# A change to a kernel

A Trainium2 kernel in raw Bass. Each change is traced through the code before it is run; then its result is given, and at the end why.

## The inputs

From the reference program:

~~~python
D_MODEL = 1024
BATCH = 1
SEQ = 512
DEPTH = 2
HEAD_DIM = 64
BLOCK = 128
EPS = 1e-6
FOX_HEADS = 4
MLA_HEADS = 4
MLA_Q_RANK = 256
MLA_KV_RANK = 128
MLA_NOPE_DIM = 64
MLA_ROPE_DIM = 32
MLA_V_DIM = 64
ROPE_THETA = 10000.0
SWA_HEADS = 4
SWA_KV_HEADS = 2
WINDOW = 128
DSA_HEADS = 4
DSA_IDX_HEADS = 8
DSA_IDX_DIM = 32
DSA_TOPK_MAX = 256
N_ALIBI = SWA_HEADS + DSA_HEADS
N_EXPERTS = 16
N_GROUPS = 4
EXPERTS_PER_GROUP = N_EXPERTS // N_GROUPS
TOP_K_EXPERTS = 2
D_EXPERT = 256
IN_SIZES = (
    FOX_HEADS * HEAD_DIM, FOX_HEADS * HEAD_DIM, FOX_HEADS * HEAD_DIM, FOX_HEADS,
    MLA_Q_RANK, MLA_KV_RANK, MLA_ROPE_DIM,
    SWA_HEADS * HEAD_DIM, SWA_KV_HEADS * HEAD_DIM, SWA_KV_HEADS * HEAD_DIM,
    DSA_HEADS * HEAD_DIM, HEAD_DIM, HEAD_DIM,
    DSA_IDX_HEADS * DSA_IDX_DIM, DSA_IDX_DIM, DSA_IDX_HEADS,
)
N_IN = sum(IN_SIZES)
D_MIX = FOX_HEADS * HEAD_DIM + MLA_HEADS * MLA_V_DIM + SWA_HEADS * HEAD_DIM + DSA_HEADS * HEAD_DIM
def setup_inputs(seed: int = 0) -> dict:
    key = jax.random.key(seed)
    ks = jax.random.split(key, 24)
    f32 = jnp.float32
    nrm = lambda k, shape, s: jax.random.normal(k, shape, f32) * s
    D = D_MODEL
    return {
        'x': nrm(ks[0], (BATCH, SEQ, D), 1.0),
        'c': nrm(ks[1], (BATCH, D), 1.0),
        'w_ada': nrm(ks[2], (DEPTH, D, 6 * D), 0.5 * D ** -0.5),
        'b_ada': nrm(ks[3], (DEPTH, 6 * D), 0.02),
        'g_norm1': 1.0 + nrm(ks[4], (DEPTH, D), 0.02),
        'w_in': nrm(ks[5], (DEPTH, D, N_IN), D ** -0.5),
        'b_forget': 1.0 + nrm(ks[6], (DEPTH, FOX_HEADS), 0.1),
        'g_q_mla': 1.0 + nrm(ks[7], (DEPTH, MLA_Q_RANK), 0.02),
        'w_q_up': nrm(ks[8], (DEPTH, MLA_Q_RANK, MLA_HEADS * (MLA_NOPE_DIM + MLA_ROPE_DIM)), MLA_Q_RANK ** -0.5),
        'g_kv_mla': 1.0 + nrm(ks[9], (DEPTH, MLA_KV_RANK), 0.02),
        'w_kv_up': nrm(ks[10], (DEPTH, MLA_KV_RANK, MLA_HEADS * (MLA_NOPE_DIM + MLA_V_DIM)), MLA_KV_RANK ** -0.5),
        'sinks': nrm(ks[11], (DEPTH, SWA_HEADS), 0.5),
        'w_out': nrm(ks[12], (DEPTH, D_MIX, D), D_MIX ** -0.5),
        'g_norm2': 1.0 + nrm(ks[13], (DEPTH, D), 0.02),
        'w_router': nrm(ks[14], (D, N_EXPERTS), D ** -0.5),
        'b_router': nrm(ks[15], (N_EXPERTS,), 0.01),
        'w_gate': nrm(ks[16], (DEPTH, N_EXPERTS, D, D_EXPERT), D ** -0.5),
        'w_up': nrm(ks[17], (DEPTH, N_EXPERTS, D, D_EXPERT), D ** -0.5),
        'w_down': nrm(ks[18], (DEPTH, N_EXPERTS, D_EXPERT, D), D_EXPERT ** -0.5),
        'g_final': 1.0 + nrm(ks[19], (D,), 0.02),
    }
def setup_inputs(seed=0):
    import zlib
    import numpy as np
    out = dict(_drawn_inputs(seed))
    spreads = {}
    factors = {'g_norm1': 2.819,
     'b_forget': 3.225,
     'g_q_mla': 8.0,
     'g_kv_mla': 4.598,
     'g_final': 8.053,
     'sinks': 8.0}
    for name, (base, spread) in spreads.items():
        noise = np.random.default_rng([zlib.crc32(name.encode()), seed]).standard_normal(out[name].shape)
        drawn = base * np.exp(spread * noise) if base else spread * noise
        out[name] = __import__('jax').numpy.asarray(drawn.astype(out[name].dtype))
    for name, factor in factors.items():
        out[name] = (out[name] * factor).astype(out[name].dtype)
    return out
~~~

## The kernel

This version passes the check below. Parts that the changes do not touch are left out, as marked.

~~~python
import concourse.bass as bass
from concourse import mybir
import numpy as np
F32 = mybir.dt.float32
I32 = mybir.dt.int32
ALU = mybir.AluOpType
ACT = mybir.ActivationFunctionType
AX = mybir.AxisListType
P = 128
SEQ, D, DEPTH = 512, 1024, 2
TT = SEQ // P
KT = D // P
HD = 64
HEADS = 4
NE, NG, FE = 16, 4, 256
EPS = 1e-6
IDX_HEADS, IDX_DIM, TOPK = 8, 32, 128
NOPE, ROPE = 64, 32
QR, KVR = 256, 128
NEG = -1e30
TAKEN = -3e38
BIG = 3e38
SIZES = [256, 256, 256, 4, 256, 128, 32, 256, 128, 128, 256, 64, 64, 256, 32, 8]
NAMES = ["aq", "ak", "av", "af", "bcq", "bckv", "bkr", "cq", "ck", "cv", "dq", "dk", "dv", "dqi", "dki", "dwi"]
OFF = {n: int(sum(SIZES[:i])) for i, n in enumerate(NAMES)}
N_IN = sum(SIZES)
CHUNKS = [("dq", 384), ("dqi", 296), ("bcq", 384), ("aq", 384), ("ak2", 388), ("cq", 384), ("cv", 128)]
CHUNK_AT = [OFF["dq"], OFF["dqi"], OFF["bcq"], OFF["aq"], OFF["aq"] + 384, OFF["cq"], OFF["cv"]]
SLOTS, SLOT = 2, 8 * 388
ADA = 256
ADA_SLOT = KT * ADA
OWN, NEXT = 4 * D // ADA, 2 * D // ADA
MODS = OWN + NEXT
MAX_TILES = NE + 8
OTHERS = MAX_TILES - NE
GROUPS = "ABCD"
UNITS = [(g, i, h) for g in GROUPS for i in range(TT) for h in range(HEADS)]
WITH_UNITS = 12
STEPS = [(j, k) for j in range(WITH_UNITS, OWN) for k in range(KT)]
STEP_AT = {u: STEPS[len(STEPS) * u // len(UNITS):len(STEPS) * (u + 1) // len(UNITS)] for u in range(len(UNITS))}
MOD_AT = {next(u for u in range(len(UNITS)) if (j, KT - 1) in STEP_AT[u]) + 2: j for j in range(WITH_UNITS, OWN - 1)}
def keys(g, i):
    if g == "C":
        return (0, P) if i == 0 else ((i - 1) * P, 2 * P)
    return 0, P * (i + 1)
def idx_jobs(i):
    return [(("idx", i, h), "act") for h in range(IDX_HEADS)]
def mod_jobs(*chunks):
    return [(("mod", j), "dve") for j in chunks]
def h2_jobs(i):
    return [(("h2", i, 0), "act"), (("h2", i, 1), "dve")]
# ... lines 52 to 96 left out
def constants():
# ... lines 98 to 105 left out
    cos = np.tile(np.cos(ang), (8, 1))
    sin = np.tile(np.concatenate([-np.sin(ang), np.sin(ang)]), (4, 1))
    pos = np.arange(SEQ, dtype=np.float64)
    slopes = 2.0 ** (-np.arange(1, 9, dtype=np.float64))
    rows = np.zeros((2, 4 + 2 + 4 + 1 + 4 + 4, SEQ))
    for n, s in enumerate(slopes):
        at = n if n < 4 else 6 + n - 4
        rows[0, at] = -8 * s * pos
        rows[1, at] = 8 * s
    for at in (4, 5, 10):
        rows[0, at] = 1
        rows[1, at] = pos
# ... lines 118 to 123 left out
def trunk(nc, x_in, c_in, w_ada, b_ada, g_norm1, w_in, b_forget, g_q_mla, w_q_up, g_kv_mla, w_kv_up, sinks,
          w_out, g_norm2, w_router, b_router, w_gate, w_up, w_down, g_final,
          k_causal, k_window, k_cos, k_sin, k_rows, k_ident, k_route, k_zero, out):
    def sb(name, *shape):
        return nc.alloc_sbuf_tensor(name, [P, *shape], F32)
# ... lines 129 to 132 left out
    qA, kA = sb("qA", 4, SEQ), sb("kA", 4, SEQ)
    qB, kB = sb("qB", 4, SEQ), sb("kB", 4, SEQ)
    qC, kC = sb("qC", 4, SEQ), sb("kC", 2, SEQ)
    qD, kD = sb("qD", 4, SEQ), sb("kD", SEQ)
# ... lines 137 to 170 left out
    iota, before, token = route[:, 0:P], route[:, P:2 * P], route[:, 2 * P:2 * P + TT]
    ints = nc.alloc_sbuf_tensor("ints", [P, 128], I32)
# ... lines 173 to 188 left out
    rq, rk = gtB[:, 0:512], gtB[:, 512:1024]
    first_acc = tring[:, :, :].rearrange("p a n -> p (a n)").rearrange("p (j n) -> p j n", j=NEXT)
    vdT, kiwiT = tring[:, 2, :], tring[:, 3, :]
    score = tring[:, 0, :]
    relu = [pring[:, 0, :], pring[:, 1, :], pring[:, 2, :]]
    fg = [kB[0:4, n, :] for n in range(4)]
    tflat = tring[:, :, :].rearrange("p a n -> p (a n)")
    pflat = pring[:, :, :].rearrange("p a n -> p (a n)")
# ... lines 197 to 201 left out
    tiny = qi[:, 1, 400:512]
    vcf = vC[:, :, :].rearrange("p i n -> p (i n)")
    in_slot = tflat[:, 0:8 * P].rearrange("p (n s) -> p n s", n=8)
    in_tile = vcf[:, 0:8 * MAX_TILES].rearrange("p (n s) -> p n s", n=8)
    xg, ysb = [tok[:, s, :] for s in range(2)], [tok[:, 2 + s, :] for s in range(2)]
    xgT = [hT[:, 2 * s:2 * s + 2, :].rearrange("p a n -> p (a n)") for s in range(2)]
    sg = [tflat[:, D + 256 * s:D + 256 * (s + 1)] for s in range(2)]
    hid = [tflat[:, D + 512 + 256 * s:D + 512 + 256 * (s + 1)] for s in range(2)]
    norm_rows2 = nc.dram_tensor("norm_rows2", [SEQ, D], F32, kind="Internal").ap()
    y_rows = nc.dram_tensor("y_rows", [MAX_TILES * P, D], F32, kind="Internal").ap()
    banks = [nc.alloc_psum_tensor(f"bank{n}", [P, 512], F32) for n in range(8)]
    sem = nc.alloc_semaphore
    consts_landed, consts_set = sem("consts_landed"), sem("consts_set")
    layer_passed = sem("layer_passed")
    layer_end, layer_go, stored = sem("layer_end"), sem("layer_go"), sem("stored")
    c_landed, c_ready, next_ready, first_bias_ready = sem("c_landed"), sem("c_ready"), sem("next_ready"), sem("first_bias_ready")
    first_ada_landed, first_bada_landed = [sem(f"first_ada_landed{n}") for n in range(4)], sem("first_bada_landed")
    first_small_landed = sem("first_small_landed")
    first_used, first_filled, first_turned, first_mod = sem("first_used"), sem("first_filled"), sem("first_turned"), sem("first_mod")
    first_step, first_squares, first_root = sem("first_step"), sem("first_squares"), sem("first_root")
    first_rows, first_scaled = sem("first_rows"), sem("first_scaled")
    fin_rows = sem("fin_rows")
    small_landed, nsink_ready = sem("small_landed"), sem("nsink_ready")
    ada_landed, ada_used = [sem(f"ada_landed{n}") for n in range(2)], sem("ada_used")
    win_landed = [sem(f"win_landed{n}") for n in range(len(CHUNKS))]
    rope_landed, wout_landed = sem("rope_landed"), sem("wout_landed")
    psum_filled, act_drained, dve_drained = sem("psum_filled"), sem("act_drained"), sem("dve_drained")
    dve_step, act_step = sem("dve_step"), sem("act_step")
    squares_ready, root_ready, xhat_ready = sem("squares_ready"), sem("root_ready"), sem("xhat_ready")
    relu_used, topk_done = sem("relu_used"), sem("topk_done")
    cq_squared, latents_ready, krope_ready = sem("cq_squared"), sem("latents_ready"), sem("krope_ready")
# ... lines 233 to 248 left out
    sp_passed, pool_passed, dve_passed, pe_passed = [sem(f"{e}_passed") for e in ("sp", "pool", "dve", "pe")]
# ... lines 250 to 256 left out
    for name, engine in jobs:
        count[engine] += 1
        ordinal[name] = count[engine]
    RING = 6
    def bank(name):
        return banks[index[name] % RING]
    def wait_filled(eng, name):
        eng.wait_ge(psum_filled, index[name] + 1)
    def wait_drained(eng, name):
        eng.wait_ge(act_drained if drainer[name] == "act" else dve_drained, ordinal[name])
    def wait_bank(pe, name):
        if index[name] >= RING:
            wait_drained(pe, jobs[index[name] - RING][0])
    def slot(n, cols):
        at = (n % SLOTS) * SLOT
        return wbuf[:, at:at + KT * cols].rearrange("p (k n) -> p k n", k=KT)
    def ada_slot(j):
        at = KT * D + (j % 2) * ADA_SLOT
        return wbuf[:, at:at + ADA_SLOT].rearrange("p (k n) -> p k n", k=KT)
    def first_slot(j):
        if j % 4 < 2:
            return ada_slot(j % 4)
        return (qB, kB)[j % 4 - 2][:, :, :].rearrange("p h n -> p (h n)").rearrange("p (k n) -> p k n", k=KT)
    def mod_col(j):
        return (2 * D // P + j * (ADA // P)) % 48
    wo = wbuf[:, 0:KT * D].rearrange("p (k n) -> p k n", k=KT)
    def expert(s):
        b = s * 6144
        return (wbuf[:, b:b + 2048].rearrange("p (k f) -> p k f", k=KT),
                wbuf[:, b + 2048:b + 4096].rearrange("p (k f) -> p k f", k=KT),
                wbuf[:, b + 4096:b + 6144].rearrange("p (k n) -> p k n", k=2))
    chunk_last_job = ["kvD", "kiwi", "ckv", ("kA", 0), ("vA", 3), "kC", "vC"]
    last_unit = len(UNITS) - 1
    def pairs_of(eng):
        eng.wait_ge(routed, 1)
        return eng.value_load(pairs_i[0:1, 0:1], min_val=NE // 2, max_val=MAX_TILES // 2)
    CONSTS, SMALLS = 13, 19 + 2 + 1
    totals = {small_landed: SMALLS * 16, ada_used: MODS,
              ada_landed[0]: MODS // 2 * 16, ada_landed[1]: MODS // 2 * 16,
              rope_landed: 32, wout_landed: 16,
              psum_filled: len(jobs), act_drained: count["act"], dve_drained: count["dve"],
              squares_ready: 2 * TT, root_ready: 2 * TT, xhat_ready: TT, relu_used: 3 * IDX_HEADS, topk_done: 3,
              cq_squared: 3, latents_ready: 1, krope_ready: 2, qrope_ready: 1, scales_ready: 2, nsink_ready: 1,
              forget_ready: 2, forget_landed: 8 * 16, softplus_ready: 1,
              probs_ready: len(UNITS), o_filled: len(UNITS) // HEADS, o_drained: len(UNITS) // HEADS,
              diag_ready: 2, x_added: 2 * TT, gates_ready: 1, rows2_ready: TT,
              rows2_stored: 16 * TT, y_cleared: 16 * OTHERS, chosen: 1, onehots_ready: 1, routed: 1, combined: 2 * TT}
    for landed in choice_landed:
        totals[landed] = 32
    def pair_totals(pairs):
        return {gu_landed[0]: pairs * 32, gu_landed[1]: pairs * 32, d_landed[0]: pairs * 16, d_landed[1]: pairs * 16,
                idx_ready: pairs * 2, xg_landed[0]: pairs * 16, xg_landed[1]: pairs * 16, xt_filled: pairs * 4,
                xt_act: pairs * 2 + 2, xt_dve: pairs * 2 + 2, gu_filled: pairs * 2, silu_ready: pairs * 2,
                hidden_ready: pairs * 2 + 2, down_filled: pairs * 4 + 4, y_taken: pairs * 4 + 8,
                y_stored[0]: pairs * 16 + 16, y_stored[1]: pairs * 16 + 16}
    for landed in win_landed[1:]:
        totals[landed] = 16
    with nc.Block() as block:
        @block.gpsimd
        def _(pool):
            nc.gpsimd.memset(ones[:, :], 1.0).then_inc(consts_set, 1)
            nc.gpsimd.memset(epsc, EPS).then_inc(consts_set, 1)
            nc.gpsimd.memset(onec, 1.0).then_inc(consts_set, 1)
            with pool.Fori(0, DEPTH) as l:
                pool.sem_inc(xt_act, 2)
                pool.sem_inc(xt_dve, 2)
                pool.sem_inc(y_taken, 8)
                pool.sem_inc(hidden_ready, 2)
                pool.sem_inc(down_filled, 4)
                pool.sem_inc(y_stored[0], 16)
                pool.sem_inc(y_stored[1], 16)
                for m, name in enumerate([("cq", 0), ("cq", 1), "ckv"]):
                    wait_drained(pool, name)
                    src = cqT[:, m, :] if m < 2 else ckvT
                    nc.gpsimd.tensor_tensor(sqT[:, m, :], src, src, ALU.mult).then_inc(cq_squared, 1)
                wait_drained(pool, "kr")
                pool.wait_ge(rope_landed, 32)
                nc.gpsimd.tensor_tensor(krT[0:32, :], krT[0:32, :], cosT[0:32, :], ALU.mult).then_inc(krope_ready, 1)
                nc.gpsimd.tensor_tensor(krS[0:32, :], krS[0:32, :], sinT[0:32, :], ALU.mult).then_inc(krope_ready, 1)
                pool.wait_ge(rows2_stored, 16 * TT)
                wait_drained(pool, "inv")
                pairs = pairs_of(pool)
                with pool.Fori(0, pairs) as pair:
                    for s in range(2):
                        t = pair * 2 + s
                        pool.wait_ge(xt_act, t + 1)
                        pool.wait_ge(xt_dve, t + 1)
                        nc.gpsimd.tensor_copy(gather_idx[s], token_of[:, bass.ds(t, 1)]).then_inc(idx_ready, 1)
                        pool.wait_ge(idx_ready, t + 1)
                        pool.sem_inc(pool_passed, 1)
# ... lines 347 to 352 left out
                for i in range(TT):
                    for c, dst in enumerate((tok[:, i, :], hT[:, 2 * i:2 * i + 2, :].rearrange("p a n -> p (a n)"))):
                        pool.indirect_dma_start(dst, None, y_rows,
                                                bass.IndirectOffsetOnAxis(ap=row_of[:, c * TT + i:c * TT + i + 1], axis=0))\
# ... lines 357 to 367 left out
        def _(act):
            step = [0]
            def link(ins):
                step[0] += 1
                ins.then_inc(act_step, 1)
                act.wait_ge(act_step, step[0])
            def norm_root(i, squares, roots, n):
                nc.scalar.activation(tok[:, i, :], x[:, i, :], ACT.Square, accum_out=ss[:, i:i + 1]).then_inc(squares, 1)
                act.wait_ge(squares, n)
                nc.scalar.activation(rstd[:, i:i + 1], ss[:, i:i + 1], ACT.Sqrt, bias=epsc, scale=1.0 / D).then_inc(roots, 1)
            def drain(name, *moves):
                wait_filled(act, name)
                for dst, src in moves:
                    last = nc.scalar.activation(dst, src, ACT.Copy)
                last.then_inc(act_drained, 1)
            def drain_pair(name, dst, m):
                b = bank(name)
                drain(name, (dst[0:64, 2 * m, :], b[0:64, :]), (dst[0:64, 2 * m + 1, :], b[64:128, :]))
            act.wait_ge(c_landed, 16)
            nc.scalar.activation(cact, cT, ACT.Silu).then_inc(c_ready, 1)
            act.wait_ge(consts_landed, CONSTS * 16)
            act.wait_ge(consts_set, 3)
            for i in range(TT):
                norm_root(i, first_squares, first_root, i + 1)
            act.wait_ge(first_small_landed, SMALLS * 16)
            act.wait_ge(first_scaled, 1)
            with act.Fori(0, DEPTH) as l:
# ... lines 395 to 406 left out
                def relus(i):
                    for h in range(IDX_HEADS):
                        n = (i - 1) * IDX_HEADS + h
                        wait_filled(act, ("idx", i, h))
                        if n >= 3:
                            act.wait_ge(relu_used, n - 2)
                        w = P * (i + 1)
                        nc.scalar.activation(relu[n % 3][:, 0:w], bank(("idx", i, h))[:, 0:w], ACT.Relu)\
                            .then_inc(act_drained, 1)
# ... lines 416 to 435 left out
                for name, dst, r in (("ssq", rq, QR), ("ssk", rk, KVR)):
                    wait_filled(act, name)
                    nc.scalar.activation(dst, bank(name)[:, :], ACT.Sqrt, bias=epsc, scale=1.0 / r).then_inc(act_drained, 1)
                for m in range(2):
                    drain_pair(("qC", m), qC, m)
# ... lines 441 to 450 left out
                def exps(u):
                    g, i, h = UNITS[u]
                    n = keys(g, i)[1] + (g == "C")
                    t = tring[:, u % 4, 0:n]
                    wait_drained(act, ("S", u))
                    nc.scalar.activation(t, t, ACT.Exp, bias=nmax[:, u:u + 1], scale=-1.0,
                                         accum_out=sums[:, u:u + 1]).then_inc(probs_ready, 1)
# ... lines 458 to 467 left out
                def spread(name):
                    for m in range(2):
                        drain((name, m), (gtB[:, m * 512:(m + 1) * 512], bank((name, m))[:, :]))
                def modulate2(dst, src, k):
                    return nc.scalar.activation(dst, src, ACT.Identity, bias=modT[:, 24 + k:25 + k],
                                                scale=scaleT[:, 8 + k:9 + k])
                def h2_half(i):
                    wait_filled(act, ("h2", i, 0))
                    for k in range(4):
                        last = modulate2(hT[:, k, i * P:(i + 1) * P], bank(("h2", i, 0))[:, k * P:(k + 1) * P], k)
                    last.then_inc(act_drained, 1)
                act.wait_ge(scales_ready, 1)
                def router(i):
                    wait_filled(act, ("router", i))
                    nc.scalar.activation(rout[:, 0, i * NE:(i + 1) * NE], bank(("router", i))[:, 0:NE], ACT.Sigmoid)\
                        .then_inc(act_drained, 1)
# ... lines 484 to 513 left out
        def _(dve):
            step = [0]
            def link(ins):
                step[0] += 1
                ins.then_inc(dve_step, 1)
                dve.wait_ge(dve_step, step[0])
            def norm_rows(i, roots, n, after, ready):
                dve.wait_ge(roots, n)
                after(nc.vector.reciprocal(rstd[:, i:i + 1], rstd[:, i:i + 1]))
                nc.vector.tensor_scalar(tok[:, i, :], x[:, i, :], rstd[:, i:i + 1], None, ALU.mult).then_inc(ready, 1)
            def first_link(ins):
                first[0] += 1
                ins.then_inc(first_step, 1)
                dve.wait_ge(first_step, first[0])
            first = [0]
            def scale1(ready):
                nc.vector.scalar_tensor_tensor(out=scaleT[:, 0:8], in0=modT[:, 8:16], scalar=1.0, in1=vecT[:, 0:8],
                                               op0=ALU.add, op1=ALU.mult).then_inc(ready, 1)
            def ada_step(out, slot, k):
                if k == 0:
                    return nc.vector.tensor_scalar(out, slot[:, 0, :], cact[:, 0:1], None, ALU.mult)
                return nc.vector.scalar_tensor_tensor(out=out, in0=slot[:, k, :], scalar=cact[:, k:k + 1], in1=out,
                                                      op0=ALU.mult, op1=ALU.add)
            def rank(dst, src, tmp):
                link(nc.vector.memset(dst, 0.0))
                G = src.shape[1]
                for j in range(4):
                    for lo, hi, op in ((0, j, ALU.is_gt), (j + 1, 4, ALU.is_ge)):
                        if lo < hi:
                            link(nc.vector.tensor_tensor(tmp[:, :, lo:hi], src[:, :, j:j + 1].to_broadcast([P, G, hi - lo]),
                                                         src[:, :, lo:hi], op))
                            link(nc.vector.tensor_tensor(dst[:, :, lo:hi], dst[:, :, lo:hi], tmp[:, :, lo:hi], ALU.add))
            dve.wait_ge(c_ready, 1)
            for j in range(NEXT):
                dve.wait_ge(first_ada_landed[j % 4], 16 * (j // 4 + 1))
                for k in range(KT):
# ... lines 550 to 552 left out
                    else:
                        ins.then_inc(first_used, 1)
                if j % 2:
                    norm_rows(j // 2, first_root, j // 2 + 1, first_link, first_rows)
            dve.wait_ge(consts_landed, CONSTS * 16)
            nc.vector.tensor_scalar(next_i, iota[:, 0:DEPTH], 1.0, float(DEPTH - 1), ALU.add, ALU.min).then_inc(next_ready, 1)
            dve.wait_ge(first_turned, 1)
# ... lines 560 to 563 left out
            dve.wait_ge(first_mod, 1)
            dve.wait_ge(first_small_landed, SMALLS * 16)
            scale1(first_scaled)
            dve.wait_ge(first_scaled, 1)
            with dve.Fori(0, DEPTH) as l:
                def mod_step(j, k):
                    if k == 0:
                        dve.wait_ge(ada_landed[j % 2], 16 * (j // 2 + 1))
                    ins = ada_step(ada_acc[:, j % 2, :], ada_slot(j), k)
                    if k < KT - 1:
                        link(ins)
                    else:
                        ins.then_inc(ada_used, 1)
                def mod_chunk(j):
                    for k in range(KT):
                        mod_step(j, k)
                def mod_drain(j):
                    at = mod_col(j)
                    wait_filled(dve, ("mod", j))
                    nc.vector.tensor_tensor(modT[:, at:at + 2], bank(("mod", j))[:, 0:2], biasT[:, 2 * j:2 * j + 2], ALU.add)\
                        .then_inc(dve_drained, 1)
# ... lines 585 to 677 left out
                    nc.vector.tensor_tensor_reduce(t[:, 0:n], bank(("S", u))[:, 0:n], mask, -scale,
                                                   nsink[:, h:h + 1] if g == "C" else BIG, ALU.add, ALU.min,
                                                   nmax[:, u:u + 1]).then_inc(dve_drained, 1)
# ... lines 681 to 684 left out
                for u in range(len(UNITS)):
# ... lines 686 to 695 left out
                    if u % HEADS == 0 and u > 0 or u == last_unit:
                        for og in ([u // HEADS - 1] if u < last_unit else [u // HEADS]):
# ... lines 698 to 701 left out
                            nc.vector.tensor_tensor(
                                tok[:, i, at:at + 256].rearrange("p (h d) -> p h d", h=HEADS),
                                banks[6 + og % 2][:, 0:256].rearrange("p (h d) -> p h d", h=HEADS),
                                rsd.unsqueeze(2).to_broadcast([P, HEADS, HD]), ALU.mult).then_inc(o_drained, 1)
                for k in range(0, KT, 2):
                    wait_filled(dve, ("mT", k))
                    nc.vector.tensor_copy(hT[:, k, :], bank(("mT", k))[:, :]).then_inc(dve_drained, 1)
                def diagonals(n, v):
                    for k in range(KT):
                        last = nc.vector.tensor_scalar(diags[n][:, k * P:(k + 1) * P], ident[:, :], v[:, k:k + 1],
                                                       None, ALU.mult)
                    last.then_inc(diag_ready, 1)
# ... lines 714 to 719 left out
                def h2_half(i):
                    wait_filled(dve, ("h2", i, 1))
                    for k in range(4):
                        last = modulate2(hT[:, 4 + k, i * P:(i + 1) * P], bank(("h2", i, 1))[:, k * P:(k + 1) * P], 4 + k)
                    last.then_inc(dve_drained, 1)
                def modulate2(dst, src, k):
                    return nc.vector.tensor_scalar(dst, src, scaleT[:, 8 + k:9 + k], modT[:, 24 + k:25 + k], ALU.mult, ALU.add)
                for i in range(TT):
# ... lines 728 to 770 left out
                nc.vector.tensor_tensor(r[7], mk[:, 0, :], mk[:, 1, :], ALU.add).then_inc(chosen, 1)
                def of_choice(dst, src):
                    for c in range(2):
                        link(nc.vector.tensor_tensor(prod[:, c, :], mk[:, c, :], src, ALU.mult))
                    link(nc.vector.tensor_reduce(dst, prod.rearrange("p c (i e) -> p (c i) e", e=NE), AX.X, ALU.add))
# ... lines 776 to 829 left out
                def turned(pair, s):
                    dve.wait_ge(xt_filled, pair * 4 + (2 * s + 2))
                    for k in range(4):
                        last = modulate2(xgT[s][:, (4 + k) * P:(5 + k) * P], banks[1][:, k * P:(k + 1) * P], 4 + k)
                    last.then_inc(xt_dve, 1)
                def hidden(pair, s):
                    dve.wait_ge(silu_ready, pair * 2 + (s + 1))
                    nc.vector.tensor_tensor(hid[s], banks[2 + s][:, 256:512], sg[s], ALU.mult).then_inc(hidden_ready, 1)
                def output(pair, s, ago=0):
                    dve.wait_ge(y_stored[s], pair * 16 + (16 - 16 * ago))
                    dve.sem_inc(dve_passed, 1)
                    for m in range(2):
                        dve.wait_ge(down_filled, pair * 4 + (2 * s + m + 5 - 4 * ago))
                        nc.vector.tensor_tensor(ysb[s][:, m * 512:(m + 1) * 512], banks[4 + 2 * s + m][:, :],
                                                gtB[:, m * 512:(m + 1) * 512], ALU.mult).then_inc(y_taken, 1)
# ... lines 845 to 866 left out
                norm_rows(TT - 1, root_ready, 2 * TT, link, xhat_ready)
                dve.wait_ge(small_landed, SMALLS * 16)
                scale1(scales_ready)
                dve.wait_ge(scales_ready, 2)
# ... lines 871 to 873 left out
            totals[dve_step] = step[0]
            dve.wait_ge(consts_landed, (CONSTS + 1) * 16)
            for i in range(TT):
                nc.vector.tensor_tensor(tok[:, i, :], tok[:, i, :], gtB[:, :], ALU.mult).then_inc(fin_rows, 1)
        @block.tensor
        def _(pe):
            def mm(dst, lhsT, rhs, first=True, last=True):
                return nc.tensor.matmul(dst, lhsT, rhs, start=first, stop=last)
            def features(name, rows, w, rhs, kt):
                wait_bank(pe, name)
                for k in range(kt):
                    last = mm(bank(name)[0:rows, :], w(k), rhs[:, k, :], k == 0, k == kt - 1)
                last.then_inc(psum_filled, 1)
            def project(name, n, at, rows):
                features(name, rows, lambda k: slot(n, CHUNKS[n][1])[:, k, at:at + rows], hT, KT)
            def turn(name, parts):
                wait_bank(pe, name)
                for dst, src, size in parts:
                    last = nc.tensor.transpose(dst, src, ident[0:size, 0:size])
                last.then_inc(psum_filled, 1)
            def turn_rows(name, k):
                turn(name, [(bank(name)[:, i * P:(i + 1) * P], tok[:, i, k * P:(k + 1) * P], P) for i in range(TT)])
            pe.wait_ge(consts_landed, CONSTS * 16)
            pe.wait_ge(consts_set, 3)
            pe.wait_ge(first_bada_landed, 16)
            nc.tensor.transpose(banks[7][:, 0:16], bada[0:16, :], ident[0:16, 0:16]).then_inc(first_turned, 1)
            pe.wait_ge(first_used, NEXT)
            for j in range(2 * NEXT):
                last = mm(banks[6][:, j:j + 1], first_acc[:, j // 2, (j % 2) * P:(j % 2 + 1) * P], ones[:, 0:1])
            last.then_inc(first_filled, 1)
            pe.wait_ge(first_mod, 1)
            pe.wait_ge(first_rows, TT)
            pe.wait_ge(first_small_landed, SMALLS * 16)
            with pe.Fori(0, DEPTH) as l:
                def mod_sum(j):
                    pe.wait_ge(ada_used, j + 1)
                    wait_bank(pe, ("mod", j))
                    for n in range(2):
                        last = mm(bank(("mod", j))[:, n:n + 1], ada_acc[:, j % 2, n * P:(n + 1) * P], ones[:, 0:1])
                    last.then_inc(psum_filled, 1)
                turn("bias", [(bank("bias")[:, 0:48], bada[0:48, :], 48)])
                for k in range(KT):
                    turn_rows(("h1", k), k)
                wait_drained(pe, ("h1", KT - 1))
                wait_drained(pe, ("h1", KT - 2))
                for m in range(2):
                    project(("qD", m), 0, m * P, P)
                project("kvD", 0, 256, P)
                mod_sum(0)
# ... lines 923 to 933 left out
                def index_scores(i):
                    for h in range(IDX_HEADS):
                        name, r = ("idx", i, h), slice(32 * (h % 4), 32 * (h % 4) + 32)
                        wait_bank(pe, name)
                        mm(bank(name)[:, 0:P * (i + 1)], qi[r, h // 4, i * P:(i + 1) * P], ki[r, 0:P * (i + 1)])\
                            .then_inc(psum_filled, 1)
                index_scores(1)
# ... lines 941 to 970 left out
                wait_bank(pe, "ssk")
                mm(bank("ssk")[:, :], ones[:, :], sqT[:, 2, :]).then_inc(psum_filled, 1)
                pe.wait_ge(win_landed[5], 16)
                for m in range(2):
                    project(("qC", m), 5, m * P, P)
                project("kC", 5, 256, P)
                mod_sum(8)
                mod_sum(9)
                pe.wait_ge(win_landed[6], 16)
                wait_bank(pe, "vC")
                for i in range(TT):
                    for k in range(KT):
                        last = mm(bank("vC")[:, i * P:(i + 1) * P], hT[:, k, i * P:(i + 1) * P], slot(6, 128)[:, k, :],
                                  k == 0, k == KT - 1)
                last.then_inc(psum_filled, 1)
# ... lines 986 to 990 left out
                for m in range(2):
                    wait_bank(pe, ("kBn", m))
                    mm(bank(("kBn", m))[:, :], wk_n[:, m * P:(m + 1) * P], ckvT).then_inc(psum_filled, 1)
                for m in range(2):
                    wait_bank(pe, ("vB", m))
                    for j in range(2):
                        i = 2 * m + j
                        last = mm(bank(("vB", m))[:, j * 256:(j + 1) * 256], ckvT[:, i * P:(i + 1) * P], wk_v[:, :])
                    last.then_inc(psum_filled, 1)
                mod_sum(10)
                mod_sum(11)
                Q = {"A": qA, "B": qB, "C": qC, "D": qD}
                K = {"A": lambda h: kA[:, h, :], "B": lambda h: kB[:, h, :], "C": lambda h: kC[:, h // 2, :],
                     "D": lambda h: kD[:, :]}
                V = {"A": lambda h, t: vA[:, t, h * HD:(h + 1) * HD], "B": lambda h, t: vB[:, t, h * HD:(h + 1) * HD],
                     "C": lambda h, t: vC[:, t, (h // 2) * HD:(h // 2 + 1) * HD], "D": lambda h, t: vD[:, t, :]}
                def unit_scores(u):
                    g, i, h = UNITS[u]
                    k0, n = keys(g, i)
                    rows = NOPE + ROPE if g == "B" else HD + 2
                    wait_bank(pe, ("S", u))
                    mm(bank(("S", u))[:, 0:n], Q[g][0:rows, h, i * P:(i + 1) * P], K[g](h)[0:rows, k0:k0 + n])\
                        .then_inc(psum_filled, 1)
                def unit_turn(u):
                    g, i, _ = UNITS[u]
                    pe.wait_ge(probs_ready, u + 1)
                    b = bank(("T", u))
                    turn(("T", u), [(b[:, t * P:(t + 1) * P], tring[:, u % 4, t * P:(t + 1) * P], P)
                                    for t in range(keys(g, i)[1] // P)])
                def unit_values(u):
                    g, i, h = UNITS[u]
                    k0, n = keys(g, i)
                    og = u // HEADS
                    if h == 0 and og >= 2:
                        pe.wait_ge(o_drained, og - 1)
                    wait_drained(pe, ("T", u))
                    for t in range(n // P):
                        last = mm(banks[6 + og % 2][:, h * HD:(h + 1) * HD], pring[:, u % 3, t * P:(t + 1) * P],
                                  V[g](h, k0 // P + t), t == 0, t == n // P - 1)
                    if h == HEADS - 1:
                        last.then_inc(o_filled, 1)
# ... lines 1032 to 1048 left out
                def spread(name, n):
                    pe.wait_ge(diag_ready, n + 1)
                    for m in range(2):
                        wait_bank(pe, (name, m))
                        mm(bank((name, m))[:, :], ones[:, :], diags[n][:, m * 512:(m + 1) * 512]).then_inc(psum_filled, 1)
                def router(i):
                    wait_drained(pe, ("h2", i, 0))
                    wait_drained(pe, ("h2", i, 1))
                    wait_bank(pe, ("router", i))
                    for k in range(KT):
                        last = mm(bank(("router", i))[:, 0:NE], hT[:, k, i * P:(i + 1) * P], wr[:, k, :],
                                  k == 0, k == KT - 1)
                    last.then_inc(psum_filled, 1)
                def h2(i):
                    pe.wait_ge(rows2_ready, i + 1)
                    for half in range(2):
                        name = ("h2", i, half)
                        turn(name, [(bank(name)[:, k * P:(k + 1) * P], tok[:, i, (4 * half + k) * P:(4 * half + k + 1) * P], P)
                                    for k in range(4)])
# ... lines 1068 to 1113 left out
                def turn_tile(pair, s):
                    pe.wait_ge(xg_landed[s], pair * 16 + 16)
                    pe.sem_inc(pe_passed, 1)
                    for half, taken in ((0, xt_act), (1, xt_dve)):
                        pe.wait_ge(taken, pair * 2 + (s + 2))
                        for k in range(4):
                            last = nc.tensor.transpose(banks[half][:, k * P:(k + 1) * P],
                                                       xg[s][:, (4 * half + k) * P:(4 * half + k + 1) * P], ident[:, :])
                        last.then_inc(xt_filled, 1)
                def gate_up(pair, s):
                    g, u, d = expert(s)
                    pe.wait_ge(xt_act, pair * 2 + (s + 3))
                    pe.wait_ge(xt_dve, pair * 2 + (s + 3))
                    pe.wait_ge(gu_landed[s], pair * 32 + 32)
                    for n in range(4):
                        w = (g, u)[n // 2]
                        for k in range(KT):
                            last = mm(banks[2 + s][:, n * P:(n + 1) * P], w[:, k, (n % 2) * P:(n % 2 + 1) * P],
                                      xgT[s][:, k * P:(k + 1) * P], k == 0, k == KT - 1)
                    last.then_inc(gu_filled, 1)
                def down(pair, s, ago=1):
                    g, u, d = expert(s)
                    pe.wait_ge(hidden_ready, pair * 2 + (s + 3 - 2 * ago))
                    pe.wait_ge(d_landed[s], pair * 16 + (16 - 16 * ago))
                    for m in range(2):
                        pe.wait_ge(y_taken, pair * 4 + (2 * s + m + 5 - 4 * ago))
                        for f in range(2):
                            last = mm(banks[4 + 2 * s + m][:, :], hid[s][:, f * P:(f + 1) * P],
                                      d[:, f, m * 512:(m + 1) * 512], f == 0, f == 1)
                        last.then_inc(down_filled, 1)
# ... lines 1144 to 1158 left out
        def _(sp):
            def flat_bias(l, first, last):
                return b_ada[bass.ds(l, 1)].rearrange("a (r n) -> (a r) n", n=P)[first:last, :]
            def layer(l, t):
                return t[bass.ds(l, 1)]
            def flat(l, t, pattern, **kw):
                return layer(l, t).rearrange(pattern, **kw)
            def load_columns(l, n, landed):
                cols = CHUNKS[n][1]
                sp.dma_start(slot(n, cols), flat(l, w_in, "a (k p) n -> p (a k) n", p=P)[:, :, CHUNK_AT[n]:CHUNK_AT[n] + cols])\
                    .then_inc(landed, 16)
            def load_small(l, after, landed):
                sp.dma_start(bada[0:32, :], flat_bias(l, 2 * D // P, 48)).then_inc(landed, 16)
                sp.dma_start(bada[32:48, :], flat_bias(after, 0, 16)).then_inc(landed, 16)
                wi_d = flat(l, w_in, "a (k p) n -> p (a k) n", p=P)
                for dst, src in [(vecT[:, 0:8], flat(l, g_norm1, "a (k p) -> p (a k)", p=P)),
                                 (vecT[:, 8:16], flat(l, g_norm2, "a (k p) -> p (a k)", p=P)),
                                 (vecT[:, 16:18], flat(l, g_q_mla, "a (k p) -> p (a k)", p=P)),
                                 (vecT[:, 18:19], flat(l, g_kv_mla, "a (k p) -> p (a k)", p=P)),
                                 (bfg[0:4, :], flat(l, b_forget, "a h -> h a")),
                                 (sinkb, layer(l, sinks).partition_broadcast(P))]:
                    sp.dma_start(dst, src, allow_slow_non_contiguous=True).then_inc(landed, 16)
                wq = flat(l, w_q_up, "a (k p) (h e) -> p (a k) h e", p=P, h=HEADS)
                for k in range(2):
                    sp.dma_start(wq_n[:, k, :].rearrange("p (h e) -> p h e", h=HEADS),
                                 wq[:, k, :, 0:NOPE]).then_inc(landed, 16)
                    sp.dma_start(wq_r[:, k, :].rearrange("p (h e) -> p h e", h=HEADS),
                                 wq[:, k, :, NOPE:]).then_inc(landed, 16)
                    for a in range(2):
                        sp.dma_start(wq_s[:, k, :].rearrange("p (h b e) -> p h b e", h=HEADS, b=2)[:, :, a, :],
                                     wq[:, k, :, NOPE + 16 * (1 - a):NOPE + 16 * (2 - a)],
                                     allow_slow_non_contiguous=True).then_inc(landed, 16)
                wkv = flat(l, w_kv_up, "a p (h b e) -> p (a h) b e", h=HEADS, b=2)
                sp.dma_start(wk_n[:, :].rearrange("p (h e) -> p h e", h=HEADS), wkv[:, :, 0, :]).then_inc(landed, 16)
                sp.dma_start(wk_v[:, :].rearrange("p (h e) -> p h e", h=HEADS), wkv[:, :, 1, :]).then_inc(landed, 16)
                for at, frm, n in ((0, 0, ROPE), (ROPE, ROPE // 2, ROPE // 2), (ROPE * 3 // 2, 0, ROPE // 2)):
                    sp.dma_start(wkr[:, :, at:at + n], wi_d[:, :, OFF["bkr"] + frm:OFF["bkr"] + frm + n],
                                 allow_slow_non_contiguous=True).then_inc(landed, 16)
            sp.dma_start(cT, c_in.rearrange("b (k p) -> p (b k)", p=P), allow_slow_non_contiguous=True).then_inc(c_landed, 16)
            def load_first_ada(j):
                wa0 = w_ada[0:1].rearrange("a (k p) n -> p (a k) n", p=P)
                sp.dma_start(first_slot(j), wa0[:, :, j * ADA:(j + 1) * ADA]).then_inc(first_ada_landed[j % 4], 16)
            load_first_ada(0)
            load_first_ada(1)
            for dst, src in [(x[:, :, :], x_in.rearrange("b (i p) d -> p (b i) d", p=P)),
                             (ident[:, :], k_ident), (route[:, :], k_route), (causal[:, :], k_causal), (window[:, :], k_window),
                             (qC[64:66, :, :], k_rows[:, 0:4, :]), (kC[64:66, :, :], k_rows[:, 4:6, :]),
                             (qD[64:66, :, :], k_rows[:, 6:10, :]), (kD[64:66, :], k_rows[:, 10, :]),
                             (qA[65:66, :, :], k_rows[0:1, 11:15, :]), (kA[64:65, :, :], k_rows[0:1, 15:19, :]),
                             (wr[:, :, :], w_router.rearrange("(k p) e -> p k e", p=P)),
                             (brt, b_router.rearrange("(a e) -> a e", a=1).partition_broadcast(P))]:
                sp.dma_start(dst, src, allow_slow_non_contiguous=True).then_inc(consts_landed, 16)
            sp.dma_start(bada[0:16, :], flat_bias(0, 0, 16)).then_inc(first_bada_landed, 16)
            for j in range(2, NEXT):
                if j >= 4:
                    sp.wait_ge(first_used, j - 3)
                load_first_ada(j)
            sp.wait_ge(first_turned, 1)
            load_small(0, min(1, DEPTH - 1), first_small_landed)
            load_columns(0, 0, first_small_landed)
            sp.wait_ge(first_used, NEXT)
            sp.wait_ge(next_ready, 1)
            with sp.Fori(0, DEPTH) as l:
                after = sp.value_load(next_i[0:1, bass.ds(l, 1)], min_val=0, max_val=DEPTH - 1)
                def load_in(n):
                    wait_filled(sp, chunk_last_job[n - SLOTS])
                    load_columns(l, n, win_landed[n])
                def load_ada(j):
                    if j >= 2:
                        sp.wait_ge(ada_used, j - 1)
                    whose, at = (l, 2 * D + j * ADA) if j < OWN else (after, (j - OWN) * ADA)
                    sp.dma_start(ada_slot(j), w_ada[bass.ds(whose, 1)].rearrange("a (k p) n -> p (a k) n", p=P)[:, :, at:at + ADA])\
                        .then_inc(ada_landed[j % 2], 16)
# ... lines 1232 to 1253 left out
                for h in range(HEADS):
                    sp.dma_start(qA[64:65, h, :], fg[0][h:h + 1, :]).then_inc(forget_landed, 16)
                    sp.dma_start(kA[65:66, h, :], fg[1][h:h + 1, :]).then_inc(forget_landed, 16)
                wait_filled(sp, "vC")
                sp.dma_start(wo, flat(l, w_out, "a (k p) n -> p (a k) n", p=P)).then_inc(wout_landed, 16)
# ... lines 1259 to 1262 left out
                def store_rows(i):
                    sp.wait_ge(rows2_ready, i + 1)
                    sp.dma_start(norm_rows2[i * P:(i + 1) * P, :], tok[:, i, :]).then_inc(rows2_stored, 16)
# ... lines 1266 to 1268 left out
                def load_gu(e, s):
                    for dst, w in zip(expert(s), (w_gate, w_up)):
                        sp.dma_start(dst, w[bass.ds(l, 1), bass.ds(e, 1)].rearrange("a e (k p) f -> p (a e k) f", p=P))\
                            .then_inc(gu_landed[s], 16)
                def load_d(e, s):
                    sp.dma_start(expert(s)[2], w_down[bass.ds(l, 1), bass.ds(e, 1)]
                                 .rearrange("a e (k p) f -> p (a e k) f", p=P)).then_inc(d_landed[s], 16)
# ... lines 1276 to 1283 left out
                def store(t, s):
                    sp.wait_ge(y_taken, t * 2 + 10)
                    sp.sem_inc(sp_passed, 1)
                    sp.dma_start(y_rows[bass.ds(t * P, P), :], ysb[s]).then_inc(y_stored[s], 16)
# ... lines 1288 to 1321 left out
_INS = ["x", "c", "w_ada", "b_ada", "g_norm1", "w_in", "b_forget", "g_q_mla", "w_q_up", "g_kv_mla", "w_kv_up",
        "sinks", "w_out", "g_norm2", "w_router", "b_router", "w_gate", "w_up", "w_down", "g_final"]
def kernel(**inputs):
# ... lines 1325 to 1330 left out
    for name, a in given.items():
        arrays[f"in_{name}"] = a
        args.append(nc.dram_tensor(f"in_{name}", a.shape, mybir.dt.from_np(a.dtype), kind="ExternalInput").ap())
    args.append(nc.dram_tensor("out_0", (1, SEQ, D), F32, kind="ExternalOutput").ap())
# ... lines 1335 to 1338 left out
~~~

## The check

Each version is built for the chip and then run in the instruction-level simulator with its race detector on. The run must end, and the outputs must be finite and agree with the reference within bounds. A version can fail by a data race, a semaphore race, a deadlock, NaN or inf, wrong values, a read of memory that it has not written, or a refusal by the build. The simulator fills memory that was never written with NaN and refuses most reads of bytes that still belong to an earlier tile.

## Change 1, to the kernel above

~~~diff
--- before.py
+++ after.py
@@ -214,6 +214,7 @@
     consts_landed, consts_set = sem("consts_landed"), sem("consts_set")
     layer_passed = sem("layer_passed")
     layer_end, layer_go, stored = sem("layer_end"), sem("layer_go"), sem("stored")
+    padded, rows_landed = sem("padded"), sem("rows_landed")
     c_landed, c_ready, next_ready, first_bias_ready = sem("c_landed"), sem("c_ready"), sem("next_ready"), sem("first_bias_ready")
     first_ada_landed, first_bada_landed = [sem(f"first_ada_landed{n}") for n in range(4)], sem("first_bada_landed")
     first_small_landed = sem("first_small_landed")
@@ -290,7 +291,7 @@
     def pairs_of(eng):
         eng.wait_ge(routed, 1)
         return eng.value_load(pairs_i[0:1, 0:1], min_val=NE // 2, max_val=MAX_TILES // 2)
-    CONSTS, SMALLS = 13, 19 + 2 + 1
+    CONSTS, SMALLS = 7, 19 + 2 + 1
     totals = {small_landed: SMALLS * 16, ada_used: MODS,
               ada_landed[0]: MODS // 2 * 16, ada_landed[1]: MODS // 2 * 16,
               rope_landed: 32, wout_landed: 16,
@@ -317,6 +318,14 @@
             nc.gpsimd.memset(ones[:, :], 1.0).then_inc(consts_set, 1)
             nc.gpsimd.memset(epsc, EPS).then_inc(consts_set, 1)
             nc.gpsimd.memset(onec, 1.0).then_inc(consts_set, 1)
+            pool.wait_ge(consts_set, 3)
+            for n, t in enumerate((qC, kC, qD, kD, qA, kA)):
+                nc.gpsimd.memset(t[64:128, :, :] if t is not kD else kD[64:128, :], 0.0).then_inc(padded, 1)
+                pool.wait_ge(padded, n + 1)
+            pool.wait_ge(first_used, NEXT)
+            for n, t in enumerate((qB, kB)):
+                nc.gpsimd.memset(t[96:128, :, :], 0.0).then_inc(padded, 1)
+                pool.wait_ge(padded, n + 7)
             with pool.Fori(0, DEPTH) as l:
                 pool.sem_inc(xt_act, 2)
                 pool.sem_inc(xt_dve, 2)
@@ -903,6 +912,8 @@
             last.then_inc(first_filled, 1)
             pe.wait_ge(first_mod, 1)
             pe.wait_ge(first_rows, TT)
+            pe.wait_ge(padded, 8)
+            pe.wait_ge(rows_landed, 6 * 16)
             pe.wait_ge(first_small_landed, SMALLS * 16)
             with pe.Fori(0, DEPTH) as l:
                 def mod_sum(j):
@@ -1007,9 +1018,8 @@
                 def unit_scores(u):
                     g, i, h = UNITS[u]
                     k0, n = keys(g, i)
-                    rows = NOPE + ROPE if g == "B" else HD + 2
                     wait_bank(pe, ("S", u))
-                    mm(bank(("S", u))[:, 0:n], Q[g][0:rows, h, i * P:(i + 1) * P], K[g](h)[0:rows, k0:k0 + n])\
+                    mm(bank(("S", u))[:, 0:n], Q[g][:, h, i * P:(i + 1) * P], K[g](h)[:, k0:k0 + n])\
                         .then_inc(psum_filled, 1)
                 def unit_turn(u):
                     g, i, _ = UNITS[u]
@@ -1202,9 +1212,6 @@
             load_first_ada(1)
             for dst, src in [(x[:, :, :], x_in.rearrange("b (i p) d -> p (b i) d", p=P)),
                              (ident[:, :], k_ident), (route[:, :], k_route), (causal[:, :], k_causal), (window[:, :], k_window),
-                             (qC[64:66, :, :], k_rows[:, 0:4, :]), (kC[64:66, :, :], k_rows[:, 4:6, :]),
-                             (qD[64:66, :, :], k_rows[:, 6:10, :]), (kD[64:66, :], k_rows[:, 10, :]),
-                             (qA[65:66, :, :], k_rows[0:1, 11:15, :]), (kA[64:65, :, :], k_rows[0:1, 15:19, :]),
                              (wr[:, :, :], w_router.rearrange("(k p) e -> p k e", p=P)),
                              (brt, b_router.rearrange("(a e) -> a e", a=1).partition_broadcast(P))]:
                 sp.dma_start(dst, src, allow_slow_non_contiguous=True).then_inc(consts_landed, 16)
@@ -1213,6 +1220,11 @@
                 if j >= 4:
                     sp.wait_ge(first_used, j - 3)
                 load_first_ada(j)
+            sp.wait_ge(padded, 6)
+            for dst, src in [(qC[64:66, :, :], k_rows[:, 0:4, :]), (kC[64:66, :, :], k_rows[:, 4:6, :]),
+                             (qD[64:66, :, :], k_rows[:, 6:10, :]), (kD[64:66, :], k_rows[:, 10, :]),
+                             (qA[65:66, :, :], k_rows[0:1, 11:15, :]), (kA[64:65, :, :], k_rows[0:1, 15:19, :])]:
+                sp.dma_start(dst, src).then_inc(rows_landed, 16)
             sp.wait_ge(first_turned, 1)
             load_small(0, min(1, DEPTH - 1), first_small_landed)
             load_columns(0, 0, first_small_landed)
~~~

### Trace

1. The hunks in order.
 - Two semaphores are added: `padded` and `rows_landed`.
 - `CONSTS` goes from 13 to 7.
 - Pool gains six memsets of partitions 64 to 127 of qC, kC, qD, kD, qA, kA, then a wait on `first_used`, then two memsets of partitions 96 to 127 of qB and kB.
 - PE gains two waits before its layer loop.
 - `unit_scores` contracts over all 128 partitions instead of 66 or 96.
 - SP loses six entries of the constant list and issues the same six copies later on `rows_landed`, behind `sp.wait_ge(padded, 6)`.

2. Does 7 match the list? What is left is x, ident, route, causal, window, wr and brt, which is 7 copies and 112 increments. ACT, DVE and PE all wait on `CONSTS * 16` = 112. The closing wait, `(CONSTS + 1) * 16` = 128, expects one further copy, as 14 * 16 did before with 13. That copy is in left-out lines, but the relation is unchanged. Every printed wait is written with `CONSTS`, so the count agrees.

3. Can two increments meet one `padded` wait? Pool issues a memset that increments, then waits `n + 1`: 1, 2, up to 6. The second loop waits `n + 7`: 7 and 8. Each increment is awaited before the next memset is issued, so each value has one source. SP waits for 6, which is exactly the first six; PE waits for 8, the total. `padded` is neither in `totals` nor written inside the layer loop, and it is used before the loops only. `rows_landed` receives 6 * 16 = 96 and is awaited at 96, the full sum, so no partial completions of several copies can meet it. This agrees with the Trainium skill's DMA page, where only the full increments show that all data landed.

4. Are the memsets legal? qC, qD, qA and kA have shape [P, 4, 512] and kC [P, 2, 512], so `t[64:128, :, :]` has three indices for three dimensions. kD is [P, 512] and the conditional takes `kD[64:128, :]`. The start partitions are 64 and 96, with 64 and 32 partitions, and the memory is SBUF, which GpSimd may write. Each conditional expression is evaluated before `memset` is called, and the `.then_inc` applies to the call. Nothing here is out of range.

5. Do the row copies and the first six memsets race? The memset of qC writes rows 64 to 127 and the copy writes rows 64 and 65. Both write the same bytes, so the order matters: reversed, it would erase the position rows. SP holds at `sp.wait_ge(padded, 6)` and issues the copies only after the sixth memset completed. The layer copies `qA[64:65, h, :]` and `kA[65:66, h, :]` are issued later on SP, so they too follow the six memsets. They touch row 64 of qA and row 65 of kA, while the constant copies touch row 65 of qA and row 64 of kA. The partitions are disjoint, so unordered completion of those DMAs does not matter.

6. Do the copies still pass the builder without `allow_slow_non_contiguous=True`? For qC, source and destination are 2 by 4 by 512 with a unit step in the last dimension. For kD it is 2 by 512. For qA it is 1 by 4 by 512. Every innermost run is 512 floats, 2 KiB, so none is an element-wise copy needing the flag; the `fg` copies in the loop carry no flag either and have the same run.

7. qB and kB serve as first-phase slots: `first_slot(j)` for j = 2, 3, 6, 7 fills all 128 partitions. Would Pool clear rows that a later copy or a DVE read still uses? `first_used` gets one increment per j; NEXT = 2 * 1024 / 256 = 8. Pool waits for 8, so the last `ada_step`, j = 7, k = 7, has completed, with every copy landed before its read. Earlier k steps lie behind the DVE chain, though three lines of that chain are left out. No further write by `load_first_ada` follows j = 7. The memsets are therefore after every first-phase use.

8. Could these waits lock? SP needs 6 of `padded`, which Pool produces from its own `consts_set` and its memsets alone. Pool's wait for `first_used` = 8 needs DVE and SP's `load_first_ada` copies, all issued before SP's new wait. DVE in that stretch needs `first_root` from ACT, which needs `consts_landed` 112 and `consts_set` 3; both are issued earlier. PE's new waits come after `first_filled` is incremented, so DVE's `first_mod` chain is not held by them. SP's `first_turned` comes from PE before the new PE waits. No cycle is formed.

9. Are all 128 rows of each score operand written before the first read?
 - C and D: rows 0 to 63 are drained, 64 and 65 copied, 66 to 127 zero.
 - A: rows 0 to 63 drained, 64 and 65 by constant and forget copies, 66 to 127 zero.
 - B: rows 0 to 95 were already read by the old form, and 96 to 127 are zeroed.

 PE waits for `padded` 8 and `rows_landed` 96 before any layer, so NaN from untouched memory cannot enter. The new products are 0 * 0, and the scores are unchanged.

10. Is the new shape legal? `Q[g][:, h, i * P:(i + 1) * P]` is 128 by 128, and `K[g](h)[:, k0:k0 + n]` is 128 by n with n at most 512. For D, `kD[:, :]` is sliced again on the free dimension. Both operands start at partition 0. The output is `bank(("S", u))[:, 0:n]`, one bank at most.

11. Does the zero padding survive into layer 2? The printed writers are `drain_pair` into rows 0 to 63 of qC, the forget copies at rows 64 and 65, and `fg = kB[0:4, n, :]` on four partitions. None reaches the padding. The persistent constant rows in qA, kA, qC, kC, qD and kD are never reloaded in the loop as printed, so full-height reuse of those buffers would already have spoilt them. For qB and kB no such argument exists; buffers such as `diags` are defined in left-out lines, so a reuse there cannot be excluded. Finite leftovers in only one of the two would still be multiplied by zero.

12. Weighing: no printed line gives a race, a lock or an unwritten read. The riskiest access is the 128-row read of qB and kB, closed by `pool.wait_ge(first_used, NEXT)` together with `pe.wait_ge(padded, 8)`. The remaining doubt is an unseen alias of both qB and kB, which would give wrong values in the second layer. The forecast is a pass.

Verdict before the run: it passes the check (chance of passing: 83 in 100).

### Result

The version passed the check.

## Why change 1 passed

A near version failed with a data race:

~~~text
RaceCondition: Serialization hazard (Pool instruction with Q7 core 4 writing SBUF partitions 64-79 then Pool instruction with Q7 core 0 writing SBUF partitions 64-79): the earlier instruction is Pool instruction #7 and engine Pool is only synchronized with Pool instructions through #4 when the current instruction issues; two Q7 cores both reading, or both writing, the same 16 SBUF partitions at the same time can corrupt data and hang the Pool engine (seen on trn2 hardware). Make the Pool engine wait for the earlier instruction's completion before it issues the current one.
Earlier instruction:
[cut]
~~~

From that version to this one:

~~~diff
--- before.py
+++ after.py
@@ -319,9 +319,12 @@
             nc.gpsimd.memset(epsc, EPS).then_inc(consts_set, 1)
             nc.gpsimd.memset(onec, 1.0).then_inc(consts_set, 1)
-            for t in (qC, kC, qD, kD, qA, kA):
+            pool.wait_ge(consts_set, 3)
+            for n, t in enumerate((qC, kC, qD, kD, qA, kA)):
                 nc.gpsimd.memset(t[64:128, :, :] if t is not kD else kD[64:128, :], 0.0).then_inc(padded, 1)
+                pool.wait_ge(padded, n + 1)
             pool.wait_ge(first_used, NEXT)
-            for t in (qB, kB):
+            for n, t in enumerate((qB, kB)):
                 nc.gpsimd.memset(t[96:128, :, :], 0.0).then_inc(padded, 1)
+                pool.wait_ge(padded, n + 7)
             with pool.Fori(0, DEPTH) as l:
                 pool.sem_inc(xt_act, 2)
~~~

The easiest place to break was the change from memsets that start at partition 0 to memsets that start at 64. `ones[:, :]` starts at 0, so its core 4 writes partitions 64-79; `memset(t[64:128, ...])` starts at 64, so its core 0 writes the same partitions.

The near version issued the qC memset with no wait after the constant memsets. Its message names exactly that shape: core 4, then core 0, on partitions 64-79, with Pool instruction #7 not awaited. The pair is likely one of the three constant memsets, then qC; the message as printed does not name the buffers.

`pool.wait_ge(consts_set, 3)` removes it, since each constant memset increments `consts_set`. The rule, two Q7 cores writing the same 16 partitions, comes from the message. The Trainium skill's GPSIMD page supports its basis: consecutive Pool instructions are not a barrier between cores.

The waits on `padded` protect the later changes of start. From 64 to 96, core 2 and core 0 meet on 96-111; `n + 1` ends at 6 before qB. `n + 7` ends at 8 before the loop's instructions. Among the six memsets that start at 64 the core map is the same, so their waits in between are stricter than this hazard needs. The simulator pass settles nothing about the chip.

The trace in hindsight. The forecast was right, but the trace did not reach the real risk. Step 3 recounted the `padded` values 1 to 6 and 7 to 8 correctly, yet only for which increment meets which wait. Steps 4 and 5 checked legality and the row copies. No step compared the memsets' start partitions 0, 64 and 96, and `pool.wait_ge(consts_set, 3)` was never tested as protection. Step 12 ranked the 128-row read of qB and kB first; the near version failed earlier, among Pool's own memsets.

Steps 2, 7, 9 and 11 rested partly on left-out lines. The pass settles, in the simulator, the closing count, the written rows and the doubt about an alias that spoils the results.

To carry over. When Pool instructions are added next to others with different start partitions, work out which Q7 core touches each 16-partition block and check that a wait for the earlier instruction's completion or an explicit drain stands wherever two different cores meet, both reading or both writing.
